# A change to a kernel

A Trainium2 kernel in Tile. Each change is traced through the code before it is run; then its result is given, and at the end why.

## The reference

~~~python
import jax, jax.numpy as jnp
from jax import lax
import numpy as np
D_MODEL = 1024
BATCH = 1
SEQ = 1024
DEPTH = 1
EPS = 1e-6
MLA_HEADS = 8
MLA_NOPE = 64
MLA_ROPE = 32
MLA_VDIM = 64
MLA_Q_RANK = 384
MLA_KV_RANK = 256
MLA_QK = MLA_NOPE + MLA_ROPE
MLA_WIDTH = MLA_HEADS * MLA_VDIM
ROPE_THETA = 10000.0
Q_BLOCK = 128
GLA_HEADS = 4
GLA_DK = D_MODEL // 2
GLA_DV = D_MODEL
GLA_HK = GLA_DK // GLA_HEADS
GLA_HV = GLA_DV // GLA_HEADS
GLA_GATE_RANK = 16
GLA_GATE_NORM = 16.0
GLA_CHUNK = 64
SPLITS = (MLA_Q_RANK, MLA_KV_RANK, MLA_ROPE, MLA_WIDTH,
          GLA_DK, GLA_DK, GLA_DV, GLA_GATE_RANK, GLA_DV,
          D_MODEL, D_MODEL)
D_IN = sum(SPLITS)
kernel_name = 'hybrid_mla_gla_block'
def rmsnorm(x, g):
    xf = x.astype(jnp.float32)
    y = xf * lax.rsqrt(jnp.mean(xf * xf, axis=-1, keepdims=True) + EPS)
    return (y * g.astype(jnp.float32)).astype(x.dtype)
def rope_tables(positions):
    half = MLA_ROPE // 2
    freqs = ROPE_THETA ** (-jnp.arange(half, dtype=jnp.float32) / half)
    ang = positions.astype(jnp.float32)[..., None] * freqs
    return jnp.cos(ang)[:, :, None, :], jnp.sin(ang)[:, :, None, :]
def apply_rope(x, cos, sin):
    half = MLA_ROPE // 2
    x1 = x[..., :half].astype(jnp.float32)
    x2 = x[..., half:].astype(jnp.float32)
    return jnp.concatenate([x1 * cos - x2 * sin, x2 * cos + x1 * sin], axis=-1).astype(x.dtype)
def mla_attention(q, k, v):
    B, S, H, _ = q.shape
    nb = S // Q_BLOCK
    scale = MLA_QK ** -0.5
    qb = q.reshape(B, nb, Q_BLOCK, H, MLA_QK).transpose(1, 0, 2, 3, 4)
    kpos = jnp.arange(S)
    def block(args):
        i, qi = args
        s = jnp.einsum('bqhd,bkhd->bhqk', qi, k, preferred_element_type=jnp.float32) * scale
        qpos = i * Q_BLOCK + jnp.arange(Q_BLOCK)
        s = jnp.where(kpos[None, :] <= qpos[:, None], s, -jnp.inf)
        p = jax.nn.softmax(s, axis=-1)
        return jnp.einsum('bhqk,bkhd->bqhd', p.astype(v.dtype), v)
    o = lax.map(block, (jnp.arange(nb), qb))
    return o.transpose(1, 0, 2, 3, 4).reshape(B, S, H, MLA_VDIM)
def gla_chunked(q, k, v, log_a):
    B, S, H, DK = q.shape
    DV = v.shape[-1]
    C = GLA_CHUNK
    N = S // C
    def chunks(t):
        return t.reshape(B, N, C, H, t.shape[-1]).transpose(1, 0, 3, 2, 4).astype(jnp.float32)
    qc = chunks(q) * (DK ** -0.5)
    kc, vc, gc = chunks(k), chunks(v), chunks(log_a)
    b = jnp.cumsum(gc, axis=3)
    b_last = b[:, :, :, -1:, :]
    q_in = qc * jnp.exp(b)
    k_in = kc * jnp.exp(-b)
    k_st = kc * jnp.exp(b_last - b)
    causal = jnp.tril(jnp.ones((C, C), jnp.float32))
    attn = jnp.einsum('nbhid,nbhjd->nbhij', q_in, k_in) * causal
    o_intra = jnp.einsum('nbhij,nbhjv->nbhiv', attn, vc)
    def step(state, inp):
        q_i, k_i, v_i, dec = inp
        o = jnp.einsum('bhid,bhdv->bhiv', q_i, state)
        state = dec[:, :, 0, :, None] * state + jnp.einsum('bhjd,bhjv->bhdv', k_i, v_i)
        return state, o
    s0 = jnp.zeros((B, H, DK, DV), jnp.float32)
    _, o_inter = lax.scan(step, s0, (q_in, k_st, vc, jnp.exp(b_last)))
    o = o_intra + o_inter
    return o.transpose(1, 0, 3, 2, 4).reshape(B, S, H, DV)
def setup_inputs(seed: int = 0) -> dict:
    key = jax.random.key(seed)
    ks = jax.random.split(key, 20)
    def w(k, shape, fan_in):
        return jax.random.normal(k, shape, jnp.float32) * fan_in ** -0.5
    def gain(k, shape):
        return 1.0 + 0.02 * jax.random.normal(k, shape, jnp.float32)
    x = jax.random.normal(ks[0], (BATCH, SEQ, D_MODEL), jnp.float32)
    positions = (jnp.arange(SEQ, dtype=jnp.int32)[None, :]
                 + jax.random.randint(ks[1], (BATCH, 1), 0, 64, dtype=jnp.int32))
    return {
        'x': x,
        'positions': positions,
        'g_in': gain(ks[2], (DEPTH, D_MODEL)),
        'w_in': w(ks[3], (DEPTH, D_MODEL, D_IN), D_MODEL),
        'g_q': gain(ks[4], (DEPTH, MLA_Q_RANK)),
        'w_uq': w(ks[5], (DEPTH, MLA_Q_RANK, MLA_HEADS * MLA_QK), MLA_Q_RANK),
        'g_kv': gain(ks[6], (DEPTH, MLA_KV_RANK)),
        'w_ukv': w(ks[7], (DEPTH, MLA_KV_RANK, MLA_HEADS * (MLA_NOPE + MLA_VDIM)), MLA_KV_RANK),
        'w_gla_gate': w(ks[8], (DEPTH, GLA_GATE_RANK, GLA_DK), GLA_GATE_RANK),
        'b_gla_gate': 0.01 * jax.random.normal(ks[9], (DEPTH, GLA_DK), jnp.float32),
        'g_gla': gain(ks[10], (DEPTH, GLA_HV)),
        'w_proj_mla': w(ks[11], (DEPTH, MLA_WIDTH, D_MODEL), MLA_WIDTH),
        'w_proj_gla': w(ks[12], (DEPTH, GLA_DV, D_MODEL), GLA_DV),
        'w_out': w(ks[13], (DEPTH, D_MODEL, D_MODEL), D_MODEL),
        'g_final': gain(ks[14], (D_MODEL,)),
    }
def reference(x, positions, g_in, w_in, g_q, w_uq, g_kv, w_ukv, w_gla_gate, b_gla_gate,
              g_gla, w_proj_mla, w_proj_gla, w_out, g_final):
    B, S, _ = x.shape
    cos, sin = rope_tables(positions)
    split_points = [int(p) for p in np.cumsum(SPLITS)[:-1]]
    for l in range(DEPTH):
        h = rmsnorm(x, g_in[l])
        proj = h @ w_in[l]
        (c_q, c_kv, k_r, z_mla, q_g, k_g, v_g, a_lr, z_gla,
         gate_mla, gate_gla) = jnp.split(proj, split_points, axis=-1)
        q = (rmsnorm(c_q, g_q[l]) @ w_uq[l]).reshape(B, S, MLA_HEADS, MLA_QK)
        q = jnp.concatenate([q[..., :MLA_NOPE], apply_rope(q[..., MLA_NOPE:], cos, sin)], axis=-1)
        kv = (rmsnorm(c_kv, g_kv[l]) @ w_ukv[l]).reshape(B, S, MLA_HEADS, MLA_NOPE + MLA_VDIM)
        k_nope, v_mla = kv[..., :MLA_NOPE], kv[..., MLA_NOPE:]
        k_rope = apply_rope(k_r[:, :, None, :], cos, sin)
        k = jnp.concatenate([k_nope, jnp.broadcast_to(k_rope, (B, S, MLA_HEADS, MLA_ROPE))], axis=-1)
        o_mla = mla_attention(q, k, v_mla).reshape(B, S, MLA_WIDTH)
        y_mla = (o_mla * jax.nn.silu(z_mla)) @ w_proj_mla[l]
        log_a = jax.nn.log_sigmoid((a_lr @ w_gla_gate[l] + b_gla_gate[l]).astype(jnp.float32)) / GLA_GATE_NORM
        o_gla = gla_chunked(q_g.reshape(B, S, GLA_HEADS, GLA_HK),
                            k_g.reshape(B, S, GLA_HEADS, GLA_HK),
                            v_g.reshape(B, S, GLA_HEADS, GLA_HV),
                            log_a.reshape(B, S, GLA_HEADS, GLA_HK))
        o_gla = rmsnorm(o_gla, g_gla[l]).astype(x.dtype).reshape(B, S, GLA_DV)
        y_gla = (o_gla * jax.nn.silu(z_gla)) @ w_proj_gla[l]
        merged = jax.nn.sigmoid(gate_mla) * y_mla + jax.nn.sigmoid(gate_gla) * y_gla
        x = x + merged @ w_out[l]
    return rmsnorm(x, g_final)
_drawn_inputs = setup_inputs
def setup_inputs(seed=0):
    import zlib
    import numpy as np
    out = dict(_drawn_inputs(seed))
    spreads = {}
    factors = {'g_in': 4.277,
     'g_q': 8.0,
     'g_kv': 8.0,
     'b_gla_gate': 37.368,
     'g_gla': 30.802,
     'g_final': 8.284}
    for name, (base, spread) in spreads.items():
        noise = np.random.default_rng([zlib.crc32(name.encode()), seed]).standard_normal(out[name].shape)
        drawn = base * np.exp(spread * noise) if base else spread * noise
        out[name] = __import__('jax').numpy.asarray(drawn.astype(out[name].dtype))
    for name, factor in factors.items():
        out[name] = (out[name] * factor).astype(out[name].dtype)
    return out
~~~

## The kernel

This version passes the check below. Parts that the changes do not touch are left out, as marked.

~~~python
from contextlib import ExitStack
import concourse.bass as bass
import concourse.tile as tile
from concourse import mybir
from concourse._compat import with_exitstack
F32 = mybir.dt.float32
F32R = mybir.dt.float32r
BF16 = mybir.dt.bfloat16
I32 = mybir.dt.int32
AF = mybir.ActivationFunctionType
ALU = mybir.AluOpType
PSUM = bass.MemoryType.PSUM
DRAM = bass.MemoryType.DRAM
P = 128
D = 1024
T = 1024
TH = 512
KT = 8
EPS = 1e-6
HEADS = 8
SCALE = 96 ** -0.5
DKS = 128 ** -0.5
NEG = -1e30
V_GIN, V_GQ, V_GKV, V_GGLA, V_B, V_FREQ, V_SGN = 0, 8, 11, 13, 15, 19, 20
NVEC = 22
U_MISC, U_Q, U_K, U_ZG, U_CQ, U_CKV, U_ZM, U_GM, U_GG = 0, 1, 5, 9, 17, 20, 22, 26, 34
NUNIT = 42
INV2PI = 0.15915494309189535
MAGIC = 12582912.0
# ... lines 30 to 32 left out
PI_CLAMP = 3.1415925
HALF_PI = 1.5707963267948966
@with_exitstack
def hybrid_mla_gla_block_kernel(ctx: ExitStack, tc: tile.TileContext, x, xt, pos, vec, gfin, wf, wv, wgate,
                                wuqr, wqk, wuv, wpm, wpg, wo, idn_d, msk_d, rst_d, onh_d, spread_d, out):
    nc = tc.nc
    R = lambda ap: ap.bitcast(F32)
    def pool(name, bufs=1, space=None, stack=ctx, **kw):
        if space is not None:
            kw["space"] = space
        kw["reuse_waits"] = "tile"
        return stack.enter_context(tc.tile_pool(name=name, bufs=bufs, **kw))
    def mk(pl, shape, dt, tag, bufs=None):
        kw = {} if bufs is None else {"bufs": bufs}
        return pl.tile(shape, dt, tag=tag, name=tag, **kw)
    cst = pool("cst")
    wrp = pool("wraw", 3)
    whp = pool("whi", 3)
    wlp = pool("wlo", 2)
    xgp = pool("xg")
    up = pool("u")
    dram = pool("spill", 1, DRAM)
    pj = pool("pj", 3, PSUM)
    state = {"n": 0}
    def load_w(src, shape, lo_engine=None):
        n = shape[0] * shape[1] if len(shape) == 2 else shape[0] * shape[1] * shape[2]
        def view(t):
            f = t[:, 0:n]
            if len(shape) == 2:
                return f.rearrange("p (a b) -> p a b", a=shape[0])
            return f.rearrange("p (a b c) -> p a b c", a=shape[0], b=shape[1])
        raw = mk(wrp, [P, 1024], F32, "wraw")
        nc.sync.dma_start(out=view(raw), in_=src)
        hi = mk(whp, [P, 1024], F32R, "whi")
        nc.scalar.copy(out=hi[:, 0:n], in_=raw[:, 0:n])
        lo = mk(wlp, [P, 1024], F32R, "wlo")
        eng = lo_engine or nc.vector
        eng.tensor_tensor(out=lo[:, 0:n], in0=raw[:, 0:n], in1=R(hi[:, 0:n]), op=ALU.subtract)
        return view(hi), view(lo)
    def mm3(ps, pairs):
        n = len(pairs)
        for i, ((ah, al), (bh, bl)) in enumerate(pairs):
            nc.tensor.matmul(out=ps, lhsT=ah, rhs=bh, start=(i == 0), stop=False)
            nc.tensor.matmul(out=ps, lhsT=ah, rhs=bl, start=False, stop=False)
        for i, ((ah, al), (bh, bl)) in enumerate(pairs):
            nc.tensor.matmul(out=ps, lhsT=al, rhs=bh, start=False, stop=(i == n - 1))
    def split(hi, lo, src, lo_engine=None):
        nc.scalar.copy(out=hi, in_=src)
        (lo_engine or nc.vector).tensor_tensor(out=lo, in0=src, in1=R(hi), op=ALU.subtract)
    vecs = mk(cst, [P, NVEC], F32, "vecs")
    nc.sync.dma_start(out=vecs, in_=vec)
    def vcol(base, i=0):
        return vecs[:, base + i:base + i + 1]
    def load_xg(h):
        xh = mk(xgp, [P, KT, TH], F32R, "xh")
        xl = mk(xgp, [P, KT, TH], F32R, "xl")
# ... lines 89 to 102 left out
    idr = mk(cst, [P, P], F32R, "idr")
# ... lines 104 to 107 left out
    nc.scalar.copy(out=wgs[0:96, :], in_=gates_raw[0:96, 0:512])
# ... lines 109 to 111 left out
    msk = mk(cst, [P, 3, P], F32, "msk")
# ... lines 113 to 115 left out
    onh = mk(cst, [P, 256], F32R, "onh")
    nc.vector.tensor_copy(out=onh, in_=onh_raw[:, 0:256])
    spr_raw = mk(wrp, [P, 1024], F32, "wraw")
    nc.sync.dma_start(out=spr_raw[0:16, 0:512], in_=spread_d)
    spr = mk(cst, [16, 4, P], F32R, "spr")
    nc.vector.tensor_copy(out=spr, in_=spr_raw[0:16, 0:512].rearrange("p (a b) -> p a b", a=4))
    onec = mk(cst, [P, 1], F32, "onec")
    nc.vector.memset(onec, 1.0)
    one2 = mk(cst, [P, 2], F32, "one2")
    nc.vector.memset(one2, 1.0)
    hpi = mk(cst, [P, 1], F32, "hpi")
    nc.vector.memset(hpi, HALF_PI)
    mhalf = mk(cst, [P, 8], F32, "mhalf")
    nc.vector.memset(mhalf, -0.5)
    ggh = mk(cst, [P, 2], F32, "ggh")
    nc.vector.tensor_scalar(out=ggh, in0=vecs[:, V_GGLA:V_GGLA + 2], scalar1=0.5, scalar2=None, op0=ALU.mult)
    junk = mk(cst, [P, D], BF16, "junk")
    gst = [mk(cst, [P, 256], F32, f"gst{g}") for g in range(4)]
    ugd = dram.tile([8, P, TH], F32, tag="ugd", name="ugd")
    gtd = dram.tile([16, P, TH], F32, tag="gtd", name="gtd")
    vsp = dram.tile([P, 4, HEADS, P], F32R, tag="vsp", name="vsp")
    ksp = dram.tile([HEADS, 64, 2, TH], F32R, tag="ksp", name="ksp")
    def rsqrt_cols(dst, ssq, inv_n):
        n = ssq.shape[-1]
        ms = mk(up, [P, n], F32, f"ms{n}", bufs=2)
        nc.vector.tensor_scalar(out=ms, in0=ssq, scalar1=inv_n, scalar2=EPS, op0=ALU.mult, op1=ALU.add)
        nc.gpsimd.tensor_tensor(out=dst, in0=ms, in1=mhalf[:, 0:n], op=ALU.pow)
    def bcast_row(cols, dst):
        ps = mk(pj, [P, TH], F32, "pj")
        for t in range(4):
            nc.tensor.matmul(out=ps[:, t * P:(t + 1) * P], lhsT=cols[:, t:t + 1].broadcast_to([P, P]), rhs=idn,
                             start=True, stop=True)
        nc.scalar.copy(out=dst, in_=ps)
    for h in range(2):
        ssq = mk(up, [P, 4], F32, "ssq")
        for t in range(4):
            xr = mk(wrp, [P, 1024], F32, "wraw")
            nc.sync.dma_start(out=xr, in_=x[h, t])
            nc.scalar.activation(junk, xr, AF.Square, accum_out=ssq[:, t:t + 1])
        rcol = mk(up, [P, 4], F32, "rcol")
        rsqrt_cols(rcol, ssq, 1.0 / D)
        rbc = mk(up, [P, TH], F32, "rbc")
        bcast_row(rcol, rbc)
        xh, xl = xg.pop(h) if h in xg else load_xg(h)
        def proj(w, nk=KT):
            wh, wl = w
            ps = mk(pj, [P, TH], F32, "pj")
            mm3(ps, [((wh[:, k, :], wl[:, k, :]), (xh[:, k, :], xl[:, k, :])) for k in range(nk)])
            return ps
        def silu2(ps, dst, tmp_pool):
            zr = mk(tmp_pool, [P, TH], F32, "zr")
            nc.vector.tensor_tensor(out=zr, in0=ps, in1=rbc, op=ALU.mult)
            th = mk(tmp_pool, [P, TH], F32, "th")
            nc.scalar.activation(th, zr, AF.Tanh, scale=0.5)
            nc.vector.scalar_tensor_tensor(out=dst, in0=th, scalar=onec, in1=zr, op0=ALU.add, op1=ALU.mult)
        def gate(i, tmp_pool):
            ps = proj(load_w(wf[U_GM + i], (8, 128)))
            zr = mk(tmp_pool, [P, TH], F32, "zr")
            nc.vector.tensor_tensor(out=zr, in0=ps, in1=rbc, op=ALU.mult)
            th = mk(tmp_pool, [P, TH], F32, "th")
            nc.scalar.activation(th, zr, AF.Tanh, scale=0.5)
            nc.sync.dma_start(out=gtd[i], in_=th)
        krr = mk(up, [P, TH], F32, "krr")
        with ExitStack() as gs:
# ... lines 180 to 189 left out
            S = []
# ... lines 191 to 204 left out
            for g in range(4):
# ... lines 206 to 274 left out
                oraw = mk(gp2, [P, 4, 256], F32, "oraw")
                oss = mk(gp2, [P, 4], F32, "oss")
                for cp in range(2):
                    ups = mk(gps, [P, 2, 256], F32, "ups")
                    ops = mk(gps, [P, 2, 256], F32, "ops", bufs=2)
                    for a in range(2):
                        c = 2 * cp + a
                        cs = slice(c * P, (c + 1) * P)
                        if not (h == 1 and c == 3):
                            mm3(ups[:, a, :], [((kth[:, cs], ktl[:, cs]), (vh[:, c, :], vl[:, c, :]))])
                        prs = [((ath[:, c, :], atl[:, c, :]), (vh[:, c, :], vl[:, c, :]))]
                        if sh is not None:
                            prs.append(((qh[:, cs], ql[:, cs]), (sh, sl)))
                        mm3(ops[:, a, :], prs)
                        nc.scalar.copy(out=oraw[:, c, :], in_=ops[:, a, :])
                        nc.scalar.activation(junk[:, 0:256], oraw[:, c, :], AF.Square, accum_out=oss[:, c:c + 1])
                        if h == 1 and c == 3:
                            continue
                        sm = mk(gp2, [P, 256], F32, "sm")
                        if st is None:
                            nc.vector.tensor_copy(out=sm, in_=ups[:, a, :])
                        else:
                            nc.vector.tensor_tensor(out=sm, in0=ups[:, a, :], in1=st, op=ALU.add)
                        if c == 3:
                            nc.vector.tensor_scalar(out=gst[g], in0=sm, scalar1=dec[:, 4:5], scalar2=None, op0=ALU.mult)
                        else:
                            st = mk(gp2, [P, 256], F32, "st")
                            nc.vector.tensor_scalar(out=st, in0=sm, scalar1=dec[:, c + 1:c + 2], scalar2=None,
                                                    op0=ALU.mult)
                            sh = mk(gp2, [P, 256], F32R, "sh")
# ... lines 305 to 324 left out
        um = mk(up, [P, 4, TH], F32, "um")
        with ExitStack() as as_:
# ... lines 327 to 346 left out
            nc.scalar.activation(cn, tn, AF.Sin, scale=-1.0, bias=hpi)
            def latent(u0, n, gbase, width, tag):
                raws = mk(pp, [P, 3, TH], F32, "craw")
                sq = mk(pp, [P, TH], F32, "csq")
# ... lines 351 to 373 left out
                hi = mk(ap, [P, n, TH], F32R, "chi" + tag)
                lo = mk(ap, [P, n, TH], F32R, "clo" + tag)
                for i in range(n):
                    nc.vector.scalar_tensor_tensor(out=raws[:, i, :], in0=raws[:, i, :], scalar=vcol(gbase, i), in1=fb,
                                                   op0=ALU.mult, op1=ALU.mult)
                    split(hi[:, i, :], lo[:, i, :], raws[:, i, :], nc.gpsimd)
                return hi, lo
            kvh, kvl = latent(U_CKV, 2, V_GKV, 256, "k")
            qqh, qql = latent(U_CQ, 3, V_GQ, 384, "q")
            def rotate(raw, rows):
                sw = mk(pp, [P, TH], F32, "sw")
                nc.vector.stream_shuffle(out=sw[rows], in_=raw[rows], mask=[(i + 16) % 32 for i in range(32)])
                nc.gpsimd.tensor_tensor(out=sw[rows], in0=sw[rows], in1=sn[rows], op=ALU.mult)
                nc.vector.tensor_tensor(out=raw[rows], in0=raw[rows], in1=cn[rows], op=ALU.mult)
                nc.vector.tensor_tensor(out=raw[rows], in0=raw[rows], in1=sw[rows], op=ALU.add)
            kb = [mk(ap, [P, 2, T], F32R, f"kb{i}") for i in range(2)]
            rotate(krr, slice(96, 128))
            krs = mk(pp, [P, 2, TH], F32R, "krs")
            split(krs[96:128, 0, :], krs[96:128, 1, :], krr[96:128])
            tks = slice(h * TH, (h + 1) * TH)
            for i in range(2):
                nc.scalar.copy(out=kb[i][64:96, :, tks], in_=R(krs[96:128]))
                if h == 1:
                    nc.gpsimd.dma_start(out=kb[i][64:96, :, 0:TH], in_=krsp)
                nc.vector.tensor_copy(out=kb[i][96:98, 0, 0:nk * P], in_=onec[96:98].broadcast_to([2, nk * P]))
            if h == 0:
                krsp = dram.tile([32, 2, TH], F32R, tag="krsp", name="krsp")
                nc.gpsimd.dma_start(out=krsp, in_=krs[96:128])
            w = load_w(wuqr, (2, 3, 128))
            qr = mk(ap, [P, 2, 2, TH], F32R, "qr")
            for j in range(2):
                ps = mk(pj, [P, TH], F32, "pj")
                mm3(ps, [((w[0][:, j, k, :], w[1][:, j, k, :]), (qqh[:, k, :], qql[:, k, :])) for k in range(3)])
                qrr = mk(pp, [P, TH], F32, "qrr")
                nc.scalar.copy(out=qrr, in_=ps)
                rotate(qrr, slice(0, P))
                split(qr[:, j, 0, :], qr[:, j, 1, :], qrr)
            vm = mk(ap, [P, 4, HEADS, P], F32R, "vm")
            w = load_w(wuv, (2, 512))
            for t in range(4):
                ts_ = slice(t * P, (t + 1) * P)
                ps = mk(pj, [P, TH], F32, "pj")
                mm3(ps, [((kvh[:, k, ts_], kvl[:, k, ts_]), (w[0][:, k, :], w[1][:, k, :])) for k in range(2)])
                pv = ps.rearrange("p (a b) -> p a b", a=HEADS)
                nc.scalar.copy(out=vm[:, t, :, 0:64], in_=pv)
                nc.vector.tensor_tensor(out=vm[:, t, :, 64:128], in0=pv, in1=R(vm[:, t, :, 0:64]), op=ALU.subtract)
            if h == 0:
                nc.gpsimd.dma_start(out=vsp, in_=vm)
            ps_.close()
            lp = pool("loop", 1, stack=as_)
            ap2 = pool("att2", 2, stack=as_)
            ap3 = pool("att3", 3, stack=as_)
            rs = mk(aps_, [P, TH], F32, "rs")
            for j in range(4):
                w = load_w(wqk[j], (5, 128))
                qps = mk(pj, [P, TH], F32, "pj")
                mm3(qps, [((w[0][:, k, :], w[1][:, k, :]), (qqh[:, k, :], qql[:, k, :])) for k in range(3)])
                kps = mk(pj, [P, TH], F32, "pj")
                mm3(kps, [((w[0][:, 3 + k, :], w[1][:, 3 + k, :]), (kvh[:, k, :], kvl[:, k, :])) for k in range(2)])
                if h == 1:
                    vo = mk(ap2, [P, 4, 2, P], F32R, "vo")
                    nc.gpsimd.dma_start(out=vo, in_=vsp[:, :, 2 * j:2 * j + 2, :])
                for e in range(2):
                    hd = 2 * j + e
                    es = slice(64 * e, 64 * e + 64)
                    kk = kb[e]
                    nc.scalar.copy(out=kk[0:64, 0, tks], in_=kps[es])
                    nc.vector.tensor_tensor(out=kk[0:64, 1, tks], in0=kps[es], in1=R(kk[0:64, 0, tks]), op=ALU.subtract)
                    if h == 0:
                        nc.gpsimd.dma_start(out=ksp[hd], in_=kk[0:64, :, 0:TH])
                    else:
                        nc.gpsimd.dma_start(out=kk[0:64, :, 0:TH], in_=ksp[hd])
                    qt = mk(ap2, [P, 2, TH], F32R, "qt")
                    nc.scalar.copy(out=qt[0:64, 0, :], in_=qps[es])
                    nc.vector.tensor_tensor(out=qt[0:64, 1, :], in0=qps[es], in1=R(qt[0:64, 0, :]), op=ALU.subtract)
                    rr = slice(32 * (hd % 4), 32 * (hd % 4) + 32)
                    nc.gpsimd.tensor_copy(out=qt[64:96], in_=R(qr[rr, hd // 4]))
                    mx = mk(ap2, [P, 4, 2], F32, "mx")
                    for t in range(4):
                        parts = []
                        if h == 1:
                            parts.append((0, TH))
                        parts.append((h * TH, (t + 1) * P))
                        for b, (k0, n) in enumerate(parts):
                            ps = mk(aps_, [P, TH], F32, "sc", bufs=3)
                            nc.tensor.matmul(out=ps[:, 0:n], lhsT=qt[0:96, 0, t * P:(t + 1) * P],
                                             rhs=kk[0:96, 0, k0:k0 + n], start=True, stop=True)
                            if b == len(parts) - 1:
                                nc.vector.tensor_tensor(out=ps[:, n - P:n], in0=ps[:, n - P:n], in1=msk[:, 1, :],
                                                        op=ALU.add)
                            nc.vector.reduce_max(mx[:, t, b:b + 1], ps[:, 0:n], axis=mybir.AxisListType.X)
                    if h == 1:
                        m1 = mk(ap2, [P, 4, 1], F32, "m1")
                        nc.vector.tensor_tensor(out=m1, in0=mx[:, :, 0:1], in1=mx[:, :, 1:2], op=ALU.max)
                    else:
                        m1 = mx[:, :, 0:1]
                    mt = mk(ap2, [P, 4, 2], F32R, "mt")
                    nc.vector.tensor_scalar(out=mt[:, :, 0:1], in0=m1, scalar1=-1.0, scalar2=None, op0=ALU.mult)
                    nc.vector.scalar_tensor_tensor(out=mt[:, :, 1:2], in0=m1, scalar=-1.0, in1=R(mt[:, :, 0:1]),
                                                   op0=ALU.mult, op1=ALU.subtract)
                    ps = mk(aps_, [P, TH], F32, "sc", bufs=3)
                    for t in range(4):
                        nc.tensor.matmul(out=ps[0:2, t * P:(t + 1) * P], lhsT=mt[:, t, :], rhs=idr, start=True, stop=True)
                    nc.scalar.copy(out=qt[96:98, 0, :], in_=ps[0:2])
                    ov = mk(aps_, [P, TH], F32, "ov")
                    acc = mk(ap2, [P, TH], F32, "acc")
                    for kt in range(nk):
                        q0 = max(kt - 4 * h, 0) * P
                        n = TH - q0
                        ks = slice(kt * P, (kt + 1) * P)
                        ps = mk(aps_, [P, TH], F32, "sc", bufs=3)
                        nc.tensor.matmul(out=ps[:, 0:n], lhsT=kk[0:98, 0, ks], rhs=qt[0:98, 0, q0:TH], start=True, stop=False)
                        nc.tensor.matmul(out=ps[:, 0:n], lhsT=kk[0:96, 0, ks], rhs=qt[0:96, 1, q0:TH], start=False, stop=False)
                        nc.tensor.matmul(out=ps[:, 0:n], lhsT=kk[0:96, 1, ks], rhs=qt[0:96, 0, q0:TH], start=False, stop=True)
                        if kt >= 4 * h:
                            nc.vector.tensor_tensor(out=ps[:, 0:P], in0=ps[:, 0:P], in1=msk[:, 2, :], op=ALU.add)
                        p = acc if kt == 0 else mk(ap3, [P, TH], F32, "p")
                        nc.scalar.activation(p[:, 0:n], ps[:, 0:n], AF.Exp, scale=SCALE)
                        ph = mk(ap3, [P, TH], F32R, "ph")
                        pl = mk(ap3, [P, TH], F32R, "pl")
                        nc.scalar.copy(out=ph[:, 0:n], in_=p[:, 0:n])
                        nc.vector.tensor_tensor(out=pl[:, 0:n], in0=p[:, 0:n], in1=R(ph[:, 0:n]), op=ALU.subtract)
                        if kt > 0:
                            nc.gpsimd.tensor_tensor(out=acc[:, q0:TH], in0=acc[:, q0:TH], in1=p[:, 0:n], op=ALU.add)
                        vv = vm[:, kt - 4 * h, hd, :] if kt >= 4 * h else vo[:, kt, e, :]
                        nc.tensor.matmul(out=ov[:, q0:TH], lhsT=vv, rhs=ph[:, 0:n], start=(kt == 0), stop=False)
                        nc.tensor.matmul(out=ov[:, q0:TH], lhsT=vv, rhs=pl[:, 0:n], start=False, stop=(kt == nk - 1))
                    ah = mk(lp, [P, 2, TH], F32R, "ah")
                    split(ah[:, 0, :], ah[:, 1, :], acc)
                    oh = onh[:, 126 - 2 * hd:254 - 2 * hd]
                    nc.tensor.matmul(out=rs, lhsT=oh, rhs=ah[:, 0, :], start=(hd == 0), stop=False)
                    nc.tensor.matmul(out=rs, lhsT=oh, rhs=ah[:, 1, :], start=False, stop=(hd == 7))
                    ot = mk(lp, [64, TH], F32, "ot")
                    nc.scalar.copy(out=ot, in_=ov[64:128])
                    nc.vector.tensor_tensor(out=um[es, j, :], in0=ov[0:64], in1=ot, op=ALU.add)
                    gate(2 * hd, lp)
                    gate(2 * hd + 1, lp)
                zps = proj(load_w(wf[U_ZM + j], (8, 128)))
                sz = mk(lp, [P, TH], F32, "sz")
                silu2(zps, sz, lp)
                nc.gpsimd.tensor_tensor(out=um[:, j, :], in0=um[:, j, :], in1=sz, op=ALU.mult)
            ri = mk(lp, [64, TH], F32, "ot")[0:16]
            nc.vector.reciprocal(out=ri, in_=rs[0:16])
            rih = mk(lp, [P, 2, TH], F32R, "ah")[0:16]
            split(rih[:, 0, :], rih[:, 1, :], ri)
            for j in range(4):
                ps = mk(pj, [P, TH], F32, "pj")
                nc.tensor.matmul(out=ps, lhsT=spr[:, j, :], rhs=rih[:, 0, :], start=True, stop=False)
                nc.tensor.matmul(out=ps, lhsT=spr[:, j, :], rhs=rih[:, 1, :], start=False, stop=True)
                nc.vector.tensor_tensor(out=um[:, j, :], in0=um[:, j, :], in1=ps, op=ALU.mult)
        with ExitStack() as fs:
            fp = pool("fin", 1, stack=fs)
            fp2 = pool("fin2", 2, stack=fs)
            fps = pool("finps", 5, PSUM, stack=fs)
            gh = mk(fp, [P, 8, TH], F32R, "gh")
            gl = mk(fp, [P, 8, TH], F32R, "gl")
            mhh = mk(fp, [P, 4, TH], F32R, "mhh")
# ... lines 531 to 562 left out
            for n in range(2):
                ns = slice(n * TH, (n + 1) * TH)
                ps = [mk(fps, [P, TH], F32, "y") for _ in range(4)]
                for kp in range(4):
                    w = load_w(wo[n, kp], (2, 512))
                    for t in range(4):
                        ts_ = slice(t * P, (t + 1) * P)
                        for i in range(2):
                            k = 2 * kp + i
                            nc.tensor.matmul(out=ps[t], lhsT=zh[:, k, ts_], rhs=w[0][:, i, :], start=(k == 0), stop=False)
                            nc.tensor.matmul(out=ps[t], lhsT=zh[:, k, ts_], rhs=w[1][:, i, :], start=False, stop=False)
                            nc.tensor.matmul(out=ps[t], lhsT=zl[:, k, ts_], rhs=w[0][:, i, :], start=False, stop=(k == 7))
                for t in range(4):
                    nc.vector.scalar_tensor_tensor(out=xo[t][:, ns], in0=ps[t], scalar=0.5, in1=xo[t][:, ns],
                                                   op0=ALU.mult, op1=ALU.add)
            for t in range(4):
                fsq = mk(fp2, [P, 1], F32, "fsq")
                nc.scalar.activation(junk, xo[t], AF.Square, accum_out=fsq)
                fr = mk(fp2, [P, 1], F32, "fr")
                rsqrt_cols(fr, fsq, 1.0 / D)
                nc.vector.scalar_tensor_tensor(out=xo[t], in0=xo[t], scalar=fr, in1=gf, op0=ALU.mult, op1=ALU.mult)
                nc.sync.dma_start(out=out[h, t], in_=xo[t])
_OUTS = [((1, T, D), "float32")]
_FREQ = [1.0, 0.5623413324356079, 0.3162277638912201, 0.17782793939113617, 0.10000000149011612, 0.05623413249850273,
# ... lines 587 to 589 left out
def _layout(x, positions, g_in, w_in, g_q, w_uq, g_kv, w_ukv, w_gla_gate, b_gla_gate, g_gla, w_proj_mla, w_proj_gla,
# ... lines 591 to 596 left out
    w = w_in[0]
    def tiles(m, nk):
        return m.reshape(nk, 128, -1, 128).transpose(2, 1, 0, 3)
    misc = np.zeros((D, 128), w.dtype)
# ... lines 601 to 603 left out
    wf = np.concatenate([tiles(misc, 8), tiles(w[:, 1184:1696], 8), tiles(w[:, 1696:2208], 8), tiles(w[:, 3248:4272], 8),
                         tiles(w[:, 0:384], 8), tiles(w[:, 384:640], 8), tiles(w[:, 672:1184], 8),
                         tiles(w[:, 4272:5296], 8), tiles(w[:, 5296:6320], 8)])
# ... lines 607 to 626 left out
    vec[:, V_FREQ] = np.tile(np.array(_FREQ, f), 8)
# ... lines 628 to 630 left out
    msk = np.zeros((128, 3, 128), f)
# ... lines 632 to 636 left out
    onh = np.zeros((128, 256), f)
# ... lines 638 to 645 left out
def _build(arrays):
    import concourse.bacc as _bacc
    nc = _bacc.Bacc("TRN2", target_bir_lowering=False, num_devices=1)
    args = []
    for n, a in enumerate(arrays):
        args.append(nc.dram_tensor(f"in_{n}_dram", a.shape, mybir.dt.from_np(a.dtype), kind="ExternalInput").ap())
    o = nc.dram_tensor("out_0_dram", (1, T, D), F32, kind="ExternalOutput").ap()
    args.append(o.rearrange("o (h t p) d -> (o h) t p d", h=2, t=4))
    with tile.TileContext(nc, schedule_with_timeline_sim=True) as tc:
        hybrid_mla_gla_block_kernel(tc, *args)
    return nc
def kernel(**inputs):
    from concourse.bass_utils import run_bass_kernel_spmd as _run
    arrays = _layout(**inputs)
    nc = _build(arrays)
    r = _run(nc, [{f"in_{n}_dram": a for n, a in enumerate(arrays)}], core_ids=[0])
    return r.results[0]["out_0_dram"]
~~~

## The check

Each version is built for the chip and then run in the instruction-level simulator with its race detector on. The run must end, and the outputs must be finite and agree with the reference within bounds. A version can fail by a data race, a semaphore race, a deadlock, NaN or inf, wrong values, a read of memory that it has not written, or a refusal by the build. The simulator fills memory that was never written with NaN and refuses most reads of bytes that still belong to an earlier tile. Tile gives a tile its slot at its first write; tiles of one tag take their slots in the order in which the code first writes them, while other ready work may be reordered; a deadlock over slots is found when the kernel is built. The race detector takes semaphore waits and drains, with what follows from them, as order. Queue order serves between TensorE's matmuls and transposes, except in the row-tile case below; on another engine it does not order a compute instruction's write after an earlier compute instruction's read, whatever the distance. It also counts as data races, when nothing orders them, two engines on one PSUM bank and 32-partition quadrant, reads included; two matmuls from different row tiles of one tiling mode into one bank and quadrant; and two Pool instructions in which different Q7 cores both read or both write the same 16 partitions, the cores being counted from each operand's start partition. A wait on an engine's compute instruction covers its earlier compute instructions. Most reads of SBUF or PSUM bytes last written under another tensor's name are refused, padding included.

## Change 1, to the kernel above

~~~diff
--- before.py
+++ after.py
@@ -16,6 +16,8 @@
 T = 1024
 TH = 512
 KT = 8
+NPJ = 3
+NSC = 3
 EPS = 1e-6
 HEADS = 8
 SCALE = 96 ** -0.5
@@ -52,7 +54,7 @@
     xgp = pool("xg")
     up = pool("u")
     dram = pool("spill", 1, DRAM)
-    pj = pool("pj", 3, PSUM)
+    pj = pool("pj", NPJ, PSUM)
     state = {"n": 0}
     def load_w(src, shape, lo_engine=None):
         n = shape[0] * shape[1] if len(shape) == 2 else shape[0] * shape[1] * shape[2]
@@ -129,7 +131,7 @@
     nc.vector.memset(mhalf, -0.5)
     ggh = mk(cst, [P, 2], F32, "ggh")
     nc.vector.tensor_scalar(out=ggh, in0=vecs[:, V_GGLA:V_GGLA + 2], scalar1=0.5, scalar2=None, op0=ALU.mult)
-    junk = mk(cst, [P, D], BF16, "junk")
+    junk = mk(cst, [P, 256], BF16, "junk")
     gst = [mk(cst, [P, 256], F32, f"gst{g}") for g in range(4)]
     ugd = dram.tile([8, P, TH], F32, tag="ugd", name="ugd")
     gtd = dram.tile([16, P, TH], F32, tag="gtd", name="gtd")
@@ -151,7 +153,7 @@
         for t in range(4):
             xr = mk(wrp, [P, 1024], F32, "wraw")
             nc.sync.dma_start(out=xr, in_=x[h, t])
-            nc.scalar.activation(junk, xr, AF.Square, accum_out=ssq[:, t:t + 1])
+            nc.scalar.activation(xr, xr, AF.Square, accum_out=ssq[:, t:t + 1])
         rcol = mk(up, [P, 4], F32, "rcol")
         rsqrt_cols(rcol, ssq, 1.0 / D)
         rbc = mk(up, [P, TH], F32, "rbc")
@@ -287,7 +289,7 @@
                             prs.append(((qh[:, cs], ql[:, cs]), (sh, sl)))
                         mm3(ops[:, a, :], prs)
                         nc.scalar.copy(out=oraw[:, c, :], in_=ops[:, a, :])
-                        nc.scalar.activation(junk[:, 0:256], oraw[:, c, :], AF.Square, accum_out=oss[:, c:c + 1])
+                        nc.scalar.activation(junk, oraw[:, c, :], AF.Square, accum_out=oss[:, c:c + 1])
                         if h == 1 and c == 3:
                             continue
                         sm = mk(gp2, [P, 256], F32, "sm")
@@ -386,16 +388,17 @@
                 nc.gpsimd.tensor_tensor(out=sw[rows], in0=sw[rows], in1=sn[rows], op=ALU.mult)
                 nc.vector.tensor_tensor(out=raw[rows], in0=raw[rows], in1=cn[rows], op=ALU.mult)
                 nc.vector.tensor_tensor(out=raw[rows], in0=raw[rows], in1=sw[rows], op=ALU.add)
-            kb = [mk(ap, [P, 2, T], F32R, f"kb{i}") for i in range(2)]
+            kb = [mk(ap, [P, 2, TH], F32R, f"kb{i}") for i in range(3)]
+            ko = [mk(ap, [P, 2, TH], F32R, f"ko{i}") for i in range(2)] if h == 1 else []
             rotate(krr, slice(96, 128))
             krs = mk(pp, [P, 2, TH], F32R, "krs")
             split(krs[96:128, 0, :], krs[96:128, 1, :], krr[96:128])
-            tks = slice(h * TH, (h + 1) * TH)
-            for i in range(2):
-                nc.scalar.copy(out=kb[i][64:96, :, tks], in_=R(krs[96:128]))
-                if h == 1:
-                    nc.gpsimd.dma_start(out=kb[i][64:96, :, 0:TH], in_=krsp)
-                nc.vector.tensor_copy(out=kb[i][96:98, 0, 0:nk * P], in_=onec[96:98].broadcast_to([2, nk * P]))
+            for k_ in kb:
+                nc.scalar.copy(out=k_[64:96], in_=R(krs[96:128]))
+            for k_ in ko:
+                nc.gpsimd.dma_start(out=k_[64:96], in_=krsp)
+            for k_ in kb + ko:
+                nc.vector.tensor_copy(out=k_[96:98, 0, :], in_=onec[96:98].broadcast_to([2, TH]))
             if h == 0:
                 krsp = dram.tile([32, 2, TH], F32R, tag="krsp", name="krsp")
                 nc.gpsimd.dma_start(out=krsp, in_=krs[96:128])
@@ -424,94 +427,114 @@
             ap2 = pool("att2", 2, stack=as_)
             ap3 = pool("att3", 3, stack=as_)
             rs = mk(aps_, [P, TH], F32, "rs")
-            for j in range(4):
+            ctxs = {}
+            def head_inputs(j):
                 w = load_w(wqk[j], (5, 128))
                 qps = mk(pj, [P, TH], F32, "pj")
                 mm3(qps, [((w[0][:, k, :], w[1][:, k, :]), (qqh[:, k, :], qql[:, k, :])) for k in range(3)])
                 kps = mk(pj, [P, TH], F32, "pj")
                 mm3(kps, [((w[0][:, 3 + k, :], w[1][:, 3 + k, :]), (kvh[:, k, :], kvl[:, k, :])) for k in range(2)])
+                vo = None
                 if h == 1:
                     vo = mk(ap2, [P, 4, 2, P], F32R, "vo")
                     nc.gpsimd.dma_start(out=vo, in_=vsp[:, :, 2 * j:2 * j + 2, :])
                 for e in range(2):
                     hd = 2 * j + e
                     es = slice(64 * e, 64 * e + 64)
-                    kk = kb[e]
-                    nc.scalar.copy(out=kk[0:64, 0, tks], in_=kps[es])
-                    nc.vector.tensor_tensor(out=kk[0:64, 1, tks], in0=kps[es], in1=R(kk[0:64, 0, tks]), op=ALU.subtract)
+                    kn = kb[hd % 3]
+                    nc.scalar.copy(out=kn[0:64, 0, :], in_=kps[es])
+                    nc.vector.tensor_tensor(out=kn[0:64, 1, :], in0=kps[es], in1=R(kn[0:64, 0, :]), op=ALU.subtract)
                     if h == 0:
-                        nc.gpsimd.dma_start(out=ksp[hd], in_=kk[0:64, :, 0:TH])
-                    else:
-                        nc.gpsimd.dma_start(out=kk[0:64, :, 0:TH], in_=ksp[hd])
-                    qt = mk(ap2, [P, 2, TH], F32R, "qt")
+                        nc.gpsimd.dma_start(out=ksp[hd], in_=kn[0:64])
+                    kk = (kn,)
+                    qt = mk(ap3, [P, 2, TH], F32R, "qt")
                     nc.scalar.copy(out=qt[0:64, 0, :], in_=qps[es])
                     nc.vector.tensor_tensor(out=qt[0:64, 1, :], in0=qps[es], in1=R(qt[0:64, 0, :]), op=ALU.subtract)
                     rr = slice(32 * (hd % 4), 32 * (hd % 4) + 32)
-                    nc.gpsimd.tensor_copy(out=qt[64:96], in_=R(qr[rr, hd // 4]))
-                    mx = mk(ap2, [P, 4, 2], F32, "mx")
-                    for t in range(4):
-                        parts = []
-                        if h == 1:
-                            parts.append((0, TH))
-                        parts.append((h * TH, (t + 1) * P))
-                        for b, (k0, n) in enumerate(parts):
-                            ps = mk(aps_, [P, TH], F32, "sc", bufs=3)
-                            nc.tensor.matmul(out=ps[:, 0:n], lhsT=qt[0:96, 0, t * P:(t + 1) * P],
-                                             rhs=kk[0:96, 0, k0:k0 + n], start=True, stop=True)
-                            if b == len(parts) - 1:
-                                nc.vector.tensor_tensor(out=ps[:, n - P:n], in0=ps[:, n - P:n], in1=msk[:, 1, :],
-                                                        op=ALU.add)
-                            nc.vector.reduce_max(mx[:, t, b:b + 1], ps[:, 0:n], axis=mybir.AxisListType.X)
-                    if h == 1:
-                        m1 = mk(ap2, [P, 4, 1], F32, "m1")
-                        nc.vector.tensor_tensor(out=m1, in0=mx[:, :, 0:1], in1=mx[:, :, 1:2], op=ALU.max)
-                    else:
-                        m1 = mx[:, :, 0:1]
-                    mt = mk(ap2, [P, 4, 2], F32R, "mt")
-                    nc.vector.tensor_scalar(out=mt[:, :, 0:1], in0=m1, scalar1=-1.0, scalar2=None, op0=ALU.mult)
-                    nc.vector.scalar_tensor_tensor(out=mt[:, :, 1:2], in0=m1, scalar=-1.0, in1=R(mt[:, :, 0:1]),
-                                                   op0=ALU.mult, op1=ALU.subtract)
-                    ps = mk(aps_, [P, TH], F32, "sc", bufs=3)
-                    for t in range(4):
-                        nc.tensor.matmul(out=ps[0:2, t * P:(t + 1) * P], lhsT=mt[:, t, :], rhs=idr, start=True, stop=True)
-                    nc.scalar.copy(out=qt[96:98, 0, :], in_=ps[0:2])
-                    ov = mk(aps_, [P, TH], F32, "ov")
-                    acc = mk(ap2, [P, TH], F32, "acc")
-                    for kt in range(nk):
-                        q0 = max(kt - 4 * h, 0) * P
-                        n = TH - q0
-                        ks = slice(kt * P, (kt + 1) * P)
-                        ps = mk(aps_, [P, TH], F32, "sc", bufs=3)
-                        nc.tensor.matmul(out=ps[:, 0:n], lhsT=kk[0:98, 0, ks], rhs=qt[0:98, 0, q0:TH], start=True, stop=False)
-                        nc.tensor.matmul(out=ps[:, 0:n], lhsT=kk[0:96, 0, ks], rhs=qt[0:96, 1, q0:TH], start=False, stop=False)
-                        nc.tensor.matmul(out=ps[:, 0:n], lhsT=kk[0:96, 1, ks], rhs=qt[0:96, 0, q0:TH], start=False, stop=True)
-                        if kt >= 4 * h:
-                            nc.vector.tensor_tensor(out=ps[:, 0:P], in0=ps[:, 0:P], in1=msk[:, 2, :], op=ALU.add)
-                        p = acc if kt == 0 else mk(ap3, [P, TH], F32, "p")
-                        nc.scalar.activation(p[:, 0:n], ps[:, 0:n], AF.Exp, scale=SCALE)
-                        ph = mk(ap3, [P, TH], F32R, "ph")
-                        pl = mk(ap3, [P, TH], F32R, "pl")
-                        nc.scalar.copy(out=ph[:, 0:n], in_=p[:, 0:n])
-                        nc.vector.tensor_tensor(out=pl[:, 0:n], in0=p[:, 0:n], in1=R(ph[:, 0:n]), op=ALU.subtract)
-                        if kt > 0:
-                            nc.gpsimd.tensor_tensor(out=acc[:, q0:TH], in0=acc[:, q0:TH], in1=p[:, 0:n], op=ALU.add)
-                        vv = vm[:, kt - 4 * h, hd, :] if kt >= 4 * h else vo[:, kt, e, :]
-                        nc.tensor.matmul(out=ov[:, q0:TH], lhsT=vv, rhs=ph[:, 0:n], start=(kt == 0), stop=False)
-                        nc.tensor.matmul(out=ov[:, q0:TH], lhsT=vv, rhs=pl[:, 0:n], start=False, stop=(kt == nk - 1))
-                    ah = mk(lp, [P, 2, TH], F32R, "ah")
-                    split(ah[:, 0, :], ah[:, 1, :], acc)
-                    oh = onh[:, 126 - 2 * hd:254 - 2 * hd]
-                    nc.tensor.matmul(out=rs, lhsT=oh, rhs=ah[:, 0, :], start=(hd == 0), stop=False)
-                    nc.tensor.matmul(out=rs, lhsT=oh, rhs=ah[:, 1, :], start=False, stop=(hd == 7))
-                    ot = mk(lp, [64, TH], F32, "ot")
-                    nc.scalar.copy(out=ot, in_=ov[64:128])
-                    nc.vector.tensor_tensor(out=um[es, j, :], in0=ov[0:64], in1=ot, op=ALU.add)
-                    gate(2 * hd, lp)
-                    gate(2 * hd + 1, lp)
-                zps = proj(load_w(wf[U_ZM + j], (8, 128)))
-                sz = mk(lp, [P, TH], F32, "sz")
-                silu2(zps, sz, lp)
-                nc.gpsimd.tensor_tensor(out=um[:, j, :], in0=um[:, j, :], in1=sz, op=ALU.mult)
+                    nc.scalar.copy(out=qt[64:96], in_=R(qr[rr, hd // 4]))
+                    ctxs[hd] = (kk, qt, vo)
+            def row_max(hd):
+                kk, qt, vo = ctxs[hd]
+                if h == 1:
+                    nc.gpsimd.dma_start(out=ko[hd % 2][0:64], in_=ksp[hd])
+                    kk = (ko[hd % 2],) + kk
+                    ctxs[hd] = (kk, qt, vo)
+                mx = mk(ap2, [P, 4, 2], F32, "mx")
+                for t in range(4):
+                    parts = [TH] * h + [(t + 1) * P]
+                    for b, n in enumerate(parts):
+                        ps = mk(aps_, [P, TH], F32, "sc", bufs=NSC)
+                        nc.tensor.matmul(out=ps[:, 0:n], lhsT=qt[0:96, 0, t * P:(t + 1) * P],
+                                         rhs=kk[b][0:96, 0, 0:n], start=True, stop=True)
+                        if b == len(parts) - 1:
+                            nc.vector.tensor_tensor(out=ps[:, n - P:n], in0=ps[:, n - P:n], in1=msk[:, 1, :],
+                                                    op=ALU.add)
+                        nc.vector.reduce_max(mx[:, t, b:b + 1], ps[:, 0:n], axis=mybir.AxisListType.X)
+                if h == 1:
+                    m1 = mk(ap2, [P, 4, 1], F32, "m1")
+                    nc.vector.tensor_tensor(out=m1, in0=mx[:, :, 0:1], in1=mx[:, :, 1:2], op=ALU.max)
+                else:
+                    m1 = mx[:, :, 0:1]
+                mt = mk(ap2, [P, 4, 2], F32R, "mt")
+                nc.vector.tensor_scalar(out=mt[:, :, 0:1], in0=m1, scalar1=-1.0, scalar2=None, op0=ALU.mult)
+                nc.vector.scalar_tensor_tensor(out=mt[:, :, 1:2], in0=m1, scalar=-1.0, in1=R(mt[:, :, 0:1]),
+                                               op0=ALU.mult, op1=ALU.subtract)
+                ps = mk(aps_, [P, TH], F32, "sc", bufs=NSC)
+                for t in range(4):
+                    nc.tensor.matmul(out=ps[0:2, t * P:(t + 1) * P], lhsT=mt[:, t, :], rhs=idr, start=True, stop=True)
+                nc.scalar.copy(out=qt[96:98, 0, :], in_=ps[0:2])
+            def weighted(hd):
+                kk, qt, vo = ctxs[hd]
+                j, e = hd // 2, hd % 2
+                es = slice(64 * e, 64 * e + 64)
+                ov = mk(aps_, [P, TH], F32, "ov")
+                acc = mk(ap2, [P, TH], F32, "acc")
+                for kt in range(nk):
+                    q0 = max(kt - 4 * h, 0) * P
+                    n = TH - q0
+                    kc = kk[kt // 4]
+                    ks = slice(kt % 4 * P, (kt % 4 + 1) * P)
+                    ps = mk(aps_, [P, TH], F32, "sc", bufs=NSC)
+                    nc.tensor.matmul(out=ps[:, 0:n], lhsT=kc[0:98, 0, ks], rhs=qt[0:98, 0, q0:TH], start=True, stop=False)
+                    nc.tensor.matmul(out=ps[:, 0:n], lhsT=kc[0:96, 0, ks], rhs=qt[0:96, 1, q0:TH], start=False, stop=False)
+                    nc.tensor.matmul(out=ps[:, 0:n], lhsT=kc[0:96, 1, ks], rhs=qt[0:96, 0, q0:TH], start=False, stop=True)
+                    if kt >= 4 * h:
+                        nc.vector.tensor_tensor(out=ps[:, 0:P], in0=ps[:, 0:P], in1=msk[:, 2, :], op=ALU.add)
+                    p = acc if kt == 0 else mk(ap2, [P, TH], F32, "p")
+                    nc.scalar.activation(p[:, 0:n], ps[:, 0:n], AF.Exp, scale=SCALE)
+                    ph = mk(ap3, [P, TH], F32R, "ph")
+                    pl = mk(ap3, [P, TH], F32R, "pl")
+                    nc.scalar.copy(out=ph[:, 0:n], in_=p[:, 0:n])
+                    nc.vector.tensor_tensor(out=pl[:, 0:n], in0=p[:, 0:n], in1=R(ph[:, 0:n]), op=ALU.subtract)
+                    if kt > 0:
+                        nc.gpsimd.tensor_tensor(out=acc[:, q0:TH], in0=acc[:, q0:TH], in1=p[:, 0:n], op=ALU.add)
+                    vv = vm[:, kt - 4 * h, hd, :] if kt >= 4 * h else vo[:, kt, e, :]
+                    nc.tensor.matmul(out=ov[:, q0:TH], lhsT=vv, rhs=ph[:, 0:n], start=(kt == 0), stop=False)
+                    nc.tensor.matmul(out=ov[:, q0:TH], lhsT=vv, rhs=pl[:, 0:n], start=False, stop=(kt == nk - 1))
+                ah = mk(lp, [P, 2, TH], F32R, "ah")
+                split(ah[:, 0, :], ah[:, 1, :], acc)
+                oh = onh[:, 126 - 2 * hd:254 - 2 * hd]
+                nc.tensor.matmul(out=rs, lhsT=oh, rhs=ah[:, 0, :], start=(hd == 0), stop=False)
+                nc.tensor.matmul(out=rs, lhsT=oh, rhs=ah[:, 1, :], start=False, stop=(hd == 7))
+                ot = mk(lp, [64, TH], F32, "ot")
+                nc.scalar.copy(out=ot, in_=ov[64:128])
+                nc.vector.tensor_tensor(out=um[es, j, :], in0=ov[0:64], in1=ot, op=ALU.add)
+            head_inputs(0)
+            row_max(0)
+            for hd in range(HEADS):
+                if hd + 1 < HEADS:
+                    if hd % 2 == 1:
+                        head_inputs(hd // 2 + 1)
+                    row_max(hd + 1)
+                weighted(hd)
+                gate(2 * hd, lp)
+                gate(2 * hd + 1, lp)
+                if hd % 2 == 1:
+                    j = hd // 2
+                    zps = proj(load_w(wf[U_ZM + j], (8, 128)))
+                    sz = mk(lp, [P, TH], F32, "sz")
+                    silu2(zps, sz, lp)
+                    nc.gpsimd.tensor_tensor(out=um[:, j, :], in0=um[:, j, :], in1=sz, op=ALU.mult)
             ri = mk(lp, [64, TH], F32, "ot")[0:16]
             nc.vector.reciprocal(out=ri, in_=rs[0:16])
             rih = mk(lp, [P, 2, TH], F32R, "ah")[0:16]
@@ -577,7 +600,8 @@
                                                    op0=ALU.mult, op1=ALU.add)
             for t in range(4):
                 fsq = mk(fp2, [P, 1], F32, "fsq")
-                nc.scalar.activation(junk, xo[t], AF.Square, accum_out=fsq)
+                jk = mk(fp, [P, D], BF16, "jk")
+                nc.scalar.activation(jk, xo[t], AF.Square, accum_out=fsq)
                 fr = mk(fp2, [P, 1], F32, "fr")
                 rsqrt_cols(fr, fsq, 1.0 / D)
                 nc.vector.scalar_tensor_tensor(out=xo[t], in0=xo[t], scalar=fr, in1=gf, op0=ALU.mult, op1=ALU.mult)
~~~

### Trace

1. The hunks in order.
 - Constants: `NPJ = 3`, `NSC = 3`; `pj` takes `NPJ`.
 - `junk` shrinks from 1024 to 256 BF16 columns.
 - The x statistic squares `xr` in place (tag `wraw`).
 - The GLA square writes the whole of `junk`.
 - `kb` becomes three [P, 2, 512] tiles. `ko`, two more, exists for h = 1, and the rope rows and ones rows are refilled to match.
 - The head loop becomes `head_inputs`, `row_max` and `weighted`. `qt` moves to `ap3` (3 slots), `p` to `ap2` (2 slots), and the rope copy of `qt` moves from Pool to ScalarE.
 - The driver runs `row_max(hd + 1)` before `weighted(hd)`.
 - The final square uses `jk`, [P, D] BF16 in `fp`.

2. PSUM. Both constants equal the old literals. In attention `pj` holds 3 banks, `sc` 3, `rs` 1 and `ov` 1 (if the unseen default of `aps_` is 1), which makes the full 8, as before. No PSUM tag is added, so no bank is gained.

3. `nc.scalar.activation(xr, xr, AF.Square, accum_out=...)`. Does anything need `xr` afterwards? The loop only squares it, and the projections read `xh`, `xl`. The same F32 elements are input and output of one ScalarE instruction, with equal addresses element by element. ScalarE has no two-port split that would change the traversal. The next `wraw` DMA waits for the slot release. Sound.

4. `junk`. The printed GLA use covers `oraw[:, c, :]`, 256 columns, equal to the new tile. The final square needs 1024 columns and gets `jk` of 1024. `jk` is only written, so its single slot is reused once the earlier Square ends. No printed use needs more than 256 columns of `junk`.

5. Are `kb` and `ko` fully written before reads? The matmuls read rows 0:98 of plane 0 and 0:96 of plane 1.
 - `kb`: rows 64:96, both planes, come from `R(krs[96:128])`, [32, 2, 512]. Rows 96:98 of plane 0 come from the ones copy, [2, 512]. Rows 0:64 come from `kps` in `head_inputs`, plane 0 by copy and plane 1 by subtract.
 - `ko`: rows 64:96 come by DMA from `krsp`, which the h = 0 trip wrote; at h = 0 `ko` is empty, so the name is not needed early. Rows 96:98 get ones. Rows 0:64 come from `ksp[hd]` in `row_max`, before its matmuls.
 Shapes and F32R types agree on both ends of each DMA. No unwritten row is read.

6. Does the rotation over three `kb` overwrite a live key?
 - Start: heads 0, 1 go to kb0, kb1.
 - hd = 1: `head_inputs(1)` writes heads 2, 3 into kb2, kb0. `weighted(0)` is already traced, and head 1, still pending, owns kb1.
 - hd = 3: heads 4, 5 go to kb1, kb2; pending head 3 owns kb0.
 - hd = 5: heads 6, 7 go to kb0, kb1; pending head 5 owns kb2.
 - hd = 7: no further inputs.
 The overwrites follow all old readers in code, including the `ksp` store, and the tracked write-after-read dependency supplies the wait. Two buffers would have failed here; three suffice.

7. `ko[hd % 2]` at h = 1. `row_max(1)` fills ko1 while head 0 holds ko0. `row_max(2)`, at hd = 1, refills ko0 after `weighted(0)`. `row_max(7)`, at hd = 6, refills ko1 after `weighted(5)`. Each refill follows the old reader.

8. Slots, as a deadlock question. `qt` 0, 1, 2 take three slots; `qt` 3 needs that of head 0, whose last reader `weighted(0)` is earlier in code. `vo` for pair 2 at hd = 3 needs pair 0's slot, last read in `weighted(1)`; earlier again. `qps` and `kps` are drained inside `head_inputs`, before any `gate` needs `pj`. `ov`, one slot, is emptied inside each `weighted`. The `sc` tiles end inside their own pass. Two slots for `p` need only its Exp, split and accumulate to finish. Every slot wait points to earlier code, so no cycle forms.

9. Indices. h = 0: `parts` is [(t+1)·128] with `kk = (kn,)`; `kt // 4` is 0 for kt 0..3. h = 1: `parts` is [512, (t+1)·128], and `kk = (ko, kn)`. kt 0 picks ko columns 0:128, kt 3 384:512, kt 4 kn 0:128, kt 7 kn 384:512 with q0 = 384 and n = 128. That agrees with old offsets 0..1023. `row_max` stores the extended tuple back into `ctxs` before `weighted`. `vv` indices are unchanged.

10. Is the moved copy `nc.scalar.copy(out=qt[64:96], in_=R(qr[rr, hd // 4]))` legal? Both sides are [32, 2, 512] in SBUF, start at multiples of 32 and pass through FP32; the output is F32R. Its ScalarE neighbours write rows 0:64 and later 96:98; Tile supplies the waits for the readers. The race rule on Pool cores no longer concerns it.

11. SBUF at h = 1, the tightest phase. Changes: `kb`+`ko` 16384 to 20480 (+4096), `qt` +4096, `p` −2048, `junk` −1536; net +4608 bytes.
 Visible total after the change:
 - weights 32768; `xh`, `xl` 32768; `up` about 12360
 - `cst` about 12430, counting `idn` and `wgs` at likely sizes
 - `ap`: latents 20480, keys 20480, `qr` 8192, `vm` 16384
 - `lp` 12288; `ap2` about 16540; `ap3` 24576
 Sum about 209270 against about 212992 (the Trainium skill gives roughly 208 KiB usable), leaving about 3.7 KB. Left-out constants, such as a reset mask of perhaps 2048, can enter there, so the true total cannot be formed. A hidden 4 KiB resident tile would overflow. One such candidate named is `gf`, used in the final section, and its allocation is unseen. This stays open as a build risk.

12. The final phase gains 2048 for `jk` and loses 1536 of `junk`, +512; small.

13. Accumulation. `rs` starts at hd = 0 and stops at hd = 7 in its own bank; the interleaved `row_max` groups use `sc` banks. The skill's PSUM page says a first matmul clears bits across its bank and quadrants, so separate banks keep `rs` and `ov` intact.

14. Weighing. The riskiest access is the early write of head 3's keys into kb0; `kn = kb[hd % 3]` with `weighted(0)` before `head_inputs(1)` closes it. Values, order and coverage hold. The one remaining doubt is SBUF space at h = 1, where the shrunken `junk` and `p` leave a small margin on the visible sum. The forecast is a pass, with a refusal for space as the alternative.

Verdict before the run: it passes the check (chance of passing: 80 in 100).

### Result

The version passed the check.

## Why change 1 passed

A near version produced NaN or inf:

~~~text
NonfiniteError: dt.float32@sc_2565_set:[[512, 128], [1, 512]]_acted has 3 nonfinite elements, 0.00457763671875%
~~~

From that version to this one (the hunks that bear on the fault; 4 others are left out):

~~~diff
--- before.py
+++ after.py
@@ -389,14 +389,15 @@
                 nc.vector.tensor_tensor(out=raw[rows], in0=raw[rows], in1=cn[rows], op=ALU.mult)
                 nc.vector.tensor_tensor(out=raw[rows], in0=raw[rows], in1=sw[rows], op=ALU.add)
-            kb = [mk(ap, [P, 2, T], F32R, f"kb{i}") for i in range(2)]
+            kb = [mk(ap, [P, 2, TH], F32R, f"kb{i}") for i in range(3)]
+            ko = [mk(ap, [P, 2, TH], F32R, f"ko{i}") for i in range(2)] if h == 1 else []
             rotate(krr, slice(96, 128))
             krs = mk(pp, [P, 2, TH], F32R, "krs")
             split(krs[96:128, 0, :], krs[96:128, 1, :], krr[96:128])
-            tks = slice(h * TH, (h + 1) * TH)
-            for i in range(2):
-                nc.scalar.copy(out=kb[i][64:96, :, tks], in_=R(krs[96:128]))
-                if h == 1:
-                    nc.gpsimd.dma_start(out=kb[i][64:96, :, 0:TH], in_=krsp)
-                nc.vector.tensor_copy(out=kb[i][96:98, 0, 0:nk * P], in_=onec[96:98].broadcast_to([2, nk * P]))
+            for k_ in kb:
+                nc.scalar.copy(out=k_[64:96], in_=R(krs[96:128]))
+            for k_ in ko:
+                nc.gpsimd.dma_start(out=k_[64:96], in_=krsp)
+            for k_ in kb + ko:
+                nc.vector.tensor_copy(out=k_[96:98, 0, :], in_=onec[96:98].broadcast_to([2, TH]))
             if h == 0:
                 krsp = dram.tile([32, 2, TH], F32R, tag="krsp", name="krsp")
@@ -441,12 +442,11 @@
                     hd = 2 * j + e
                     es = slice(64 * e, 64 * e + 64)
-                    kk = kb[e]
-                    nc.scalar.copy(out=kk[0:64, 0, tks], in_=kps[es])
-                    nc.vector.tensor_tensor(out=kk[0:64, 1, tks], in0=kps[es], in1=R(kk[0:64, 0, tks]), op=ALU.subtract)
+                    kn = kb[hd % 3]
+                    nc.scalar.copy(out=kn[0:64, 0, :], in_=kps[es])
+                    nc.vector.tensor_tensor(out=kn[0:64, 1, :], in0=kps[es], in1=R(kn[0:64, 0, :]), op=ALU.subtract)
                     if h == 0:
-                        nc.gpsimd.dma_start(out=ksp[hd], in_=kk[0:64, :, 0:TH])
-                    else:
-                        nc.gpsimd.dma_start(out=kk[0:64, :, 0:TH], in_=ksp[hd])
-                    qt = mk(ap2, [P, 2, TH], F32R, "qt")
+                        nc.gpsimd.dma_start(out=ksp[hd], in_=kn[0:64])
+                    kk = (kn,)
+                    qt = mk(ap3, [P, 2, TH], F32R, "qt")
                     nc.scalar.copy(out=qt[0:64, 0, :], in_=qps[es])
                     nc.vector.tensor_tensor(out=qt[0:64, 1, :], in0=qps[es], in1=R(qt[0:64, 0, :]), op=ALU.subtract)
@@ -456,14 +456,15 @@
             def row_max(hd):
                 kk, qt, vo = ctxs[hd]
+                if h == 1:
+                    nc.gpsimd.dma_start(out=ko[hd % 2][0:64], in_=ksp[hd])
+                    kk = (ko[hd % 2],) + kk
+                    ctxs[hd] = (kk, qt, vo)
                 mx = mk(ap2, [P, 4, 2], F32, "mx")
                 for t in range(4):
-                    parts = []
-                    if h == 1:
-                        parts.append((0, TH))
-                    parts.append((h * TH, (t + 1) * P))
-                    for b, (k0, n) in enumerate(parts):
+                    parts = [TH] * h + [(t + 1) * P]
+                    for b, n in enumerate(parts):
                         ps = mk(aps_, [P, TH], F32, "sc", bufs=NSC)
                         nc.tensor.matmul(out=ps[:, 0:n], lhsT=qt[0:96, 0, t * P:(t + 1) * P],
-                                         rhs=kk[0:96, 0, k0:k0 + n], start=True, stop=True)
+                                         rhs=kk[b][0:96, 0, 0:n], start=True, stop=True)
                         if b == len(parts) - 1:
                             nc.vector.tensor_tensor(out=ps[:, n - P:n], in0=ps[:, n - P:n], in1=msk[:, 1, :],
@@ -492,12 +493,13 @@
                     q0 = max(kt - 4 * h, 0) * P
                     n = TH - q0
-                    ks = slice(kt * P, (kt + 1) * P)
+                    kc = kk[kt // 4]
+                    ks = slice(kt % 4 * P, (kt % 4 + 1) * P)
                     ps = mk(aps_, [P, TH], F32, "sc", bufs=NSC)
-                    nc.tensor.matmul(out=ps[:, 0:n], lhsT=kk[0:98, 0, ks], rhs=qt[0:98, 0, q0:TH], start=True, stop=False)
-                    nc.tensor.matmul(out=ps[:, 0:n], lhsT=kk[0:96, 0, ks], rhs=qt[0:96, 1, q0:TH], start=False, stop=False)
-                    nc.tensor.matmul(out=ps[:, 0:n], lhsT=kk[0:96, 1, ks], rhs=qt[0:96, 0, q0:TH], start=False, stop=True)
+                    nc.tensor.matmul(out=ps[:, 0:n], lhsT=kc[0:98, 0, ks], rhs=qt[0:98, 0, q0:TH], start=True, stop=False)
+                    nc.tensor.matmul(out=ps[:, 0:n], lhsT=kc[0:96, 0, ks], rhs=qt[0:96, 1, q0:TH], start=False, stop=False)
+                    nc.tensor.matmul(out=ps[:, 0:n], lhsT=kc[0:96, 1, ks], rhs=qt[0:96, 0, q0:TH], start=False, stop=True)
                     if kt >= 4 * h:
                         nc.vector.tensor_tensor(out=ps[:, 0:P], in0=ps[:, 0:P], in1=msk[:, 2, :], op=ALU.add)
-                    p = acc if kt == 0 else mk(ap3, [P, TH], F32, "p")
+                    p = acc if kt == 0 else mk(ap2, [P, TH], F32, "p")
                     nc.scalar.activation(p[:, 0:n], ps[:, 0:n], AF.Exp, scale=SCALE)
                     ph = mk(ap3, [P, TH], F32R, "ph")
~~~

The likeliest break is the early `head_inputs(hd // 2 + 1)`, which runs before `weighted(hd)` at odd `hd`. It writes the keys of two later heads while head `hd` still needs its own. `kn = kb[hd % 3]` over three tiles keeps this right. At hd = 1, heads 2 and 3 go to kb2 and kb0 and head 1 keeps kb1. At hd = 3 the pending head owns kb0, at hd = 5 kb2.

The near version had `kk = kb[e]` over two tiles. At hd = 1 head 3 wrote kb1 (both halves at h = 1) before `weighted(1)` was traced. Tile keeps the traced order, so that pass multiplied head 1's queries by head 3's keys, while rows 96:98 of `qt` held the negated maximum over head 1's keys. That maximum no longer bounds the scores, so `Exp` can overflow. The message fits: the activation result of an `sc` tile has 3 nonfinite elements, and 3 of 128 × 512 is 0.004578 percent. It names no head and no pair, so heads 1, 3 and 5 are only likely.

The deciding rule comes from the code: a key tile must stay untouched until its head's last traced read. At h = 1, `ko[hd % 2]` is refilled in `row_max` after its old reader, for example ko0 for head 2 after `weighted(0)`.

On a chip. No chip run of this version is shown, and a pass in the simulator leaves that open.

The trace in hindsight. The forecast was right. Step 6 decided it: it ran the `hd % 3` rotation at hd = 1, 3 and 5 and saw that "Two buffers would have failed here", which the near version's lines bear out. Step 7 closed the same risk for `ko`.

Step 11 recounts: +4096 +4096 −2048 −1536 is 4608, and the visible sum is about 209270 with roughly 3.6 KB left. It rested on left-out constants and guessed sizes for `idn` and `wgs`; the pass settles that the kernel fits. Step 2 assumed one buffer as the default of `aps_`; the build accepted the banks.

To carry over. When a software pipeline prepares the next pair of heads before the current head is consumed, list which buffer each pending head owns at every prefetch and check that the new writes miss it. Tile orders accesses as traced, so it will not restore contents overwritten too early in the code.
